# A change to a kernel

A Trainium2 kernel in raw Bass. Each change is traced through the code before it is run; then its result is given, and at the end why.

## The inputs

From the reference program:

~~~python
D_MODEL = 1024
BATCH = 1
SEQ = 256
DEPTH = 2
N_MIXERS = 4
RMS_EPS = 1e-6
HEAD_DIM = 64
N_BUCKETS = 32
MAX_DISTANCE = 1024
N_BIAS_HEADS = D_MODEL // HEAD_DIM
POOL_WINDOWS = (2, 4, 8, 16)
N_POOL_GROUPS = len(POOL_WINDOWS)
POOL_GROUP = D_MODEL // N_POOL_GROUPS
DIL_PAIRS = ((128, 1), (512, 4), (2048, 16))
DIL_HEADS = D_MODEL // HEAD_DIM
DIFF_HEADS = D_MODEL // (2 * HEAD_DIM)
Q_BLOCK = 128
GQA_Q_HEADS = D_MODEL // HEAD_DIM
GQA_KV_HEADS = 4
GQA_WINDOW = 128
D_FF = 7 * D_MODEL // 2
N_EXPERTS = 8
TOP_K = 2
kernel_name = "hybrid_interleaved_encoder"
_drawn_inputs = setup_inputs
def setup_inputs(seed: int = 0) -> dict:
    key = jax.random.key(seed)
    ks = jax.random.split(key, 24)
    f32 = jnp.float32
    def nrm(k, shape, scale):
        return jax.random.normal(k, shape, f32) * scale
    n_a = len(range(0, DEPTH, N_MIXERS))
    n_b = len(range(1, DEPTH, N_MIXERS))
    n_c = len(range(2, DEPTH, N_MIXERS))
    n_d = len(range(3, DEPTH, N_MIXERS))
    n_f = len(range(0, DEPTH, 2))
    n_m = len(range(1, DEPTH, 2))
    D = D_MODEL
    n_dil = len(DIL_PAIRS)
    gqa_cols = (GQA_Q_HEADS + 2 * GQA_KV_HEADS) * HEAD_DIM
    return {
        "x": nrm(ks[0], (BATCH, SEQ, D), 1.0),
        "rel_bias": nrm(ks[1], (N_BUCKETS, N_BIAS_HEADS), 0.5),
        "norm_mix": 1.0 + nrm(ks[2], (DEPTH, D), 0.1),
        "norm_ffn": 1.0 + nrm(ks[3], (DEPTH, D), 0.1),
        "norm_final": 1.0 + nrm(ks[4], (D,), 0.1),
        "a_w_in": nrm(ks[5], (n_a, D, D), D ** -0.5),
        "a_w_group": nrm(ks[6], (n_a, N_POOL_GROUPS, POOL_GROUP, POOL_GROUP), POOL_GROUP ** -0.5),
        "a_scale": 1.0 + nrm(ks[7], (n_a, D), 0.1),
        "a_w_out": nrm(ks[8], (n_a, D, D), D ** -0.5),
        "b_w_in": nrm(ks[9], (n_b, D, n_dil * 3 * DIL_HEADS * HEAD_DIM), D ** -0.5),
        "b_w_out": nrm(ks[10], (n_b, DIL_HEADS * HEAD_DIM, D), (DIL_HEADS * HEAD_DIM) ** -0.5),
        "c_w_in": nrm(ks[11], (n_c, D, 3 * D), D ** -0.5),
        "c_lambda": nrm(ks[12], (n_c, 4, HEAD_DIM), 0.1),
        "c_subln": 1.0 + nrm(ks[13], (n_c, 2 * HEAD_DIM), 0.1),
        "c_w_out": nrm(ks[14], (n_c, D, D), D ** -0.5),
        "d_w_in": nrm(ks[15], (n_d, D, gqa_cols), D ** -0.5),
        "d_sink": nrm(ks[16], (n_d, GQA_Q_HEADS), 1.0),
        "d_w_out": nrm(ks[17], (n_d, GQA_Q_HEADS * HEAD_DIM, D), (GQA_Q_HEADS * HEAD_DIM) ** -0.5),
        "f_w_gate_up": nrm(ks[18], (n_f, D, 2 * D_FF), D ** -0.5),
        "f_w_down": nrm(ks[19], (n_f, D_FF, D), D_FF ** -0.5),
        "m_router": nrm(ks[20], (n_m, D, N_EXPERTS), D ** -0.5),
        "m_w_gate_up": nrm(ks[21], (n_m, N_EXPERTS, D, 2 * D_FF), D ** -0.5),
        "m_w_down": nrm(ks[22], (n_m, N_EXPERTS, D_FF, D), D_FF ** -0.5),
    }
def setup_inputs(seed=0):
    import zlib
    import numpy as np
    out = dict(_drawn_inputs(seed))
    spreads = {}
    factors = {}
    for name, (base, spread) in spreads.items():
        noise = np.random.default_rng([zlib.crc32(name.encode()), seed]).standard_normal(out[name].shape)
        drawn = base * np.exp(spread * noise) if base else spread * noise
        out[name] = __import__('jax').numpy.asarray(drawn.astype(out[name].dtype))
    for name, factor in factors.items():
        out[name] = (out[name] * factor).astype(out[name].dtype)
    return out
~~~

## The kernel

This version passes the check below. Parts that the changes do not touch are left out, as marked.

~~~python
import functools
from contextlib import ExitStack
import concourse.bass as bass
from concourse import mybir
P = 128
RAW = 9
HI = 4
CUT = 3
OVER_RAW = 7
MORE = 2
D = 1024
S = 256
NT = S // P
KD = D // P
# ... lines 15 to 20 left out
E = 8
CAP = 128
HALF_CAP = 64
LOW = 4
OVER = 4
ITEMS = E + OVER
EPS = 1e-6
# ... lines 28 to 42 left out
T_ATT = T_FFN + FFN_TILES
HALF_TILES = 20
T_MOE = T_ATT + 2 * HALF_TILES
# ... lines 46 to 49 left out
def count(i, per, plus=0):
    if isinstance(i, int):
        return i * per + plus
    register, step, first = i
    return register * (step * per) + (first * per + plus)
# ... lines 55 to 58 left out
def encoder(nc, x_in, rel_bias, gains_t, norm_ffn, norm_final, a_w_in, a_w_group, a_scale, a_w_out,
            b_w_in, b_w_out, f_w_gate_up, f_w_down, m_router, m_w_gate_up, m_w_down,
            c_ident, c_pool, c_bucket, c_band, c_class, c_tri, c_iota, c_tab, c_dump, out):
    with ExitStack() as ctx:
        sem = lambda name: ctx.enter_context(nc.semaphore(name))
        psum = lambda name: ctx.enter_context(nc.psum_tensor(name, [P, 512], F32))
        arena_bytes = (nc.sbuf_usable_end - nc.sbuf_base - 64) // 64 * 64
        arena = ctx.enter_context(nc.sbuf_tensor("arena", [P, arena_bytes // 4], F32))
        top = [nc.sbuf_base - arena_bytes]
        limit = nc.sbuf_base
        def place(name, shape, dt, parts=P):
            n = 4
            for s in shape:
                n *= s
            t = nc.alloc_sbuf_tensor_at(name, [parts] + list(shape), dt, offset=top[0])
            top[0] += (n + 31) // 32 * 32
            assert top[0] <= limit, (name, top[0] - limit)
            return t
        at_raw = top[0]
        raw = place("raw", [RAW, 2048], F32)
        top[0] = at_raw
        wlo = place("wlo", [RAW, 2048], F32R)
# ... lines 81 to 83 left out
        gain = place("gain", [2, D], F32)
        end_gain, top[0] = top[0], at_gain
        biasrev = place("biasrev", [2, 2, 2, S], F32)
        assert top[0] <= end_gain
        top[0] = end_gain
        gainT = place("gainT", [4, KD], F32)
        at_xT = top[0]
        xTh = place("xTh", [KD, S], F32R)
        xTl = place("xTl", [KD, S], F32R)
        ident = place("ident", [P], F32)
        band = place("band", [NT, S], F32)
        classes = place("classes", [2, P], F32)
        tri = place("tri", [2, P], F32)
# ... lines 97 to 107 stand in the diff
        rsum = place("rsum", [2, 2], F32)
# ... lines 109 to 113 left out
        hn = place("hn", [NT, D], F32)
        phase = top[0]
        top[0] = at_hn
        probsT = place("probsT", [2, 2, 512], F32)
        top[0] = phase
# ... lines 119 to 127 left out
        top[0] = phase
# ... lines 129 to 132 left out
        top[0] = phase
# ... lines 134 to 137 left out
        oTh = place("oTh", [4, S], F32R)
# ... lines 139 to 151 stand in the diff
        at_h = top[0]
        squares = place("squares", [NT, D], F32)
        top[0] = at_h
# ... lines 155 to 160 left out
        sel = place("sel", [NT, P], F32R)
# ... lines 162 to 172 left out
        end_moe, top[0] = top[0], at_y
# ... lines 174 to 179 stand in the diff
        tsilu = place("tsilu", [2, 256], F32)
        th = place("th", [2, 256], F32)
        fold = place("fold", [HALF_CAP], F32)
        route = place("route", [128], F32)
        placed = place("placed", [64], F32)
        spots = place("spots", [5, 64], F32)
        top[0] = end_moe
        G, U, T, X, Y0, Y1, S0, S1 = (psum(n) for n in ("bG", "bU", "bT", "bX", "bY0", "bY1", "bS0", "bS1"))
        toep_dram = nc.dram_tensor("toeplitz", (HEADS, 512), F32, kind="Internal").ap()
        hn_dram = nc.dram_tensor("normed", (S, D), F32, kind="Internal").ap()
        acc_dram = nc.dram_tensor("summed", (S + P, D), F32, kind="Internal").ap()
        x_in_done = [sem("x_in_done0"), sem("x_in_done1")]
        first_full, first_hi, first_lo = [sem(f"first_full{b}") for b in range(4)], sem("first_hi"), sem("first_lo")
# ... lines 193 to 199 stand in the diff
        ms_done, std_done, hn_done = sem("ms_done"), sem("std_done"), sem("hn_done")
        rstd_done, x_sum, sq_done = sem("rstd_done"), sem("x_sum"), sem("sq_done")
        rdiag_done, rcols_psum, rcols_done = sem("rdiag_done"), sem("rcols_psum"), sem("rcols_done")
        tx_psum, tx_hi, tx_lo = sem("tx_psum"), sem("tx_hi"), sem("tx_lo")
# ... lines 204 to 211 left out
        bias_ready = sem("bias_ready")
# ... lines 213 to 225 stand in the diff
        selT_psum, selT_ready = sem("selT_psum"), sem("selT_ready")
# ... lines 227 to 231 left out
        C_IDENT, C_GAINT, C_BUCKET, C_RELB, C_POOL, C_SCALE, C_BAND, C_CLASS, C_TRI, C_IOTA, C_ROUTER, C_GAIN3, C_GAIN4, C_TAB, C_DUMP = range(15)
# ... lines 233 to 278 left out
        def load_x(engine, a, kh):
            sl = slice(kh * 512, kh * 512 + 512)
            engine.dma_start(x[a % 2 * 64:a % 2 * 64 + 64, a // 2, sl],
                             x_in[0].rearrange("(m a) d -> a m d", a=4)[a][:, sl]).then_inc(x_in_done[kh], 16)
        def in_order(t, item):
# ... lines 284 to 290 stand in the diff
        for t in range(T_MOE + E * FFN_TILES):
# ... lines 292 to 308 left out
        def used_count(t, item, depth):
            if isinstance(item, int):
                return max(in_order(t, item) - depth + 1, 0)
            return count(item, FFN_TILES, max(t - depth + 1, T_MOE))
# ... lines 313 to 319 stand in the diff
        def make_hi(act, t, item=0):
# ... lines 321 to 325 left out
        def make_lo(dve, t, item=0):
            r, h = slots(t, item)
            dve.wait_ge(hi_done, count(item, FFN_TILES, t + 1))
            nc.vector.tensor_tensor(wlo_of(r), raw_of(r), whi[:, h].bitcast(F32), ALU.subtract).then_inc(lo_done, 1)
# ... lines 330 to 339 left out
        def mm3(pe, dst, a, b, start, stop):
            pe.matmul(dst, a[0], b[0], start=start, stop=False)
            pe.matmul(dst, a[1], b[0], start=False, stop=False)
            return pe.matmul(dst, a[0], b[1], start=False, stop=stop)
# ... lines 344 to 435 left out
        def _(pool):
# ... lines 437 to 440 left out
            for h in range(HEADS):
# ... lines 442 to 446 left out
                for qt in range(2):
# ... lines 448 to 452 left out
                    for g in range(2):
                        last = nc.gpsimd.tensor_tensor(
# ... lines 455 to 473 stand in the diff
                pool.wait_ge(from_ready, n + 1)
                rows = slice(0, HALF_CAP if n % 2 == 0 else P)
                nc.gpsimd.indirect_dma_start(e_tok[rows], None, hn_dram,
                                             bass.IndirectOffsetOnAxis(from_rows[rows, 0:1], 0)).then_inc(e_full, 16)
# ... lines 478 to 493 left out
        def _(pe):
# ... lines 495 to 507 left out
            def dense(t0, xh, xl, kbs, banks, after=(), amid=None):
                done = 0
                for n, ks in enumerate(kbs):
# ... lines 511 to 518 left out
                    mm.then_inc(tile_used, 1)
                    if n < len(after):
                        after[n]()
            KH = [range(0, 4), range(4, 8)]
            def spare(count, rows, cols):
                for _ in range(count):
                    pe.matmul(S1[:], rows, cols.rearrange("p k s -> p (k s)"), start=True, stop=True)
            pe.wait_ge(spare_zero, 2)
            spare(16, yTh[:, 0, 0:P], mixTh[:, 0:2])
            pe.wait_ge(c_in[C_IDENT], 16)
            turn_x(0, 0)
            spare(6, yTh[:, 0, 0:P], mixTh[:, 0:2])
            pe.wait_ge(tx_lo, 2)
# ... lines 532 to 617 left out
            for half in range(2):
# ... lines 619 to 642 left out
                for s in range(9):
# ... lines 644 to 649 left out
                    if half == 1 and s == 0:
                        pe.wait_ge(x_sum, 5)
# ... lines 652 to 654 left out
                    for kh in range(2):
                        tile_ready(t0 + 2 * s + kh)
                        for cb in range(4):
                            if n == 0 and kh == 0 and cb == 2:
                                turn_x(2, 1)
                            if half == 1 and s == 0 and kh == 0 and cb == 2:
# ... lines 661 to 666 stand in the diff
                            for b in range(4):
                                kb = 4 * kh + b
# ... lines 669 to 672 left out
                        if n == 0 and kh == 0:
                            pe.wait_ge(tx_lo, 12)
# ... lines 675 to 711 left out
                pe.wait_ge(o_lo, 4 * half + 4)
                project(0, 0, [3])
                project(0, 1, [3]).then_inc(tile_used, 1)
                project(1, 1, range(4))
# ... lines 716 to 758 stand in the diff
                mm.then_inc(ix_psum, 1)
            def turn_tokens(n):
                width = HALF_CAP if n % 2 == 0 else P
                pe.wait_ge(e_full, 16 * n + 16)
                for b, bank in enumerate((G, U)):
                    for kk in range(4):
                        kb = 4 * b + kk
                        mm = pe.transpose(bank[:, kk * P:kk * P + width], e_tok[0:width, kb * P:kb * P + P],
                                          ident[0:width, 0:width])
                    mm.then_inc(ga_psum, 1)
            def hidden_block(rows, c, by_half=False):
# ... lines 770 to 778 stand in the diff
# ... lines 779 to 790 left out
            def spread(h, banks):
                for part, y in enumerate((yh, yl)):
# ... lines 793 to 799 stand in the diff
                        mm = mm3(pe, backward(banks[s], 0, 512), (xh[:, kb], xl[:, kb]), wblk_backward(T_MOE + t, blk, n),
                                 start=kb == 0, stop=stop)
                    mm.then_inc(tile_used, 1)
                def turn(j):
                    bank = (T, X)[j % 2]
# ... lines 805 to 807 left out
# ... lines 808 to 821 stand in the diff
                    amid(g)
# ... lines 823 to 840 left out
            def half_item(n, k, amid=lambda g: None, late=lambda: None, by_half=False, before_down=lambda: None):
# ... lines 842 to 848 left out
                def turn(j):
# ... lines 850 to 854 left out
                    for part, rows in enumerate((gate_rows(j), up_rows(j))):
                        for c in range(4):
# ... lines 857 to 870 stand in the diff
                    amid(g)
# ... lines 872 to 891 left out
            def ahead_of(n):
                def amid(g):
                    if g == 1 and n == 0:
                        pe.wait_ge(tab_ready, 1)
                        idx_rows(0)
                    if g == PAIRS:
                        pe.wait_ge(pick_ready, n + 2)
                        if n >= 1:
# ... lines 900 to 906 stand in the diff
                full_item(2 * r + 2, r + 1, **ahead_of(2 * r + 2))
            def last_amid(g):
# ... lines 909 to 920 left out
# ... lines 921 to 931 stand in the diff
# ... lines 932 to 937 left out
        def _(act):
            def load_const(ns):
                for n in ns:
                    act.dma_start(*CONST[n]).then_inc(c_in[n], 16)
            def copy(dst, src, s, scale=1.0):
                return nc.scalar.activation(dst, src, ACT.Copy, scale=scale).then_inc(s, 1)
            def root(n):
                nc.scalar.activation(small[:, 9:10], ident[:, 0:1], ACT.Sqrt)
                if n == 0:
                    act.wait_ge(x_in_done[0], 64)
                act.wait_ge(*((x_in_done[1], 64) if n == 0 else (x_final, 1) if n == 4 else (x_sum, (2, 4, 8)[n - 1])))
                nc.scalar.activation((hn, squares)[n >= 3][:, 1], x[:, 1], ACT.Square, accum_out=ss[:, 1:2]).then_inc(sq_done, 1)
                act.wait_ge(ms_done, n + 1)
                nc.scalar.activation(std, ms, ACT.Sqrt).then_inc(std_done, 1)
            def cut_x(n, kh):
                for b, bank in ((0, G), (1, U)) if kh == 0 else ((2, T), (3, X)):
                    act.wait_ge(tx_psum, 4 * n + b + 1)
                    for kk in range(2):
                        kb = 2 * b + kk
                        last = nc.scalar.activation(xTh[:, kb], bank[:, kk * S:kk * S + S], ACT.Copy,
                                                    scale=gainT[:, n, kb:kb + 1])
                    last.then_inc(tx_hi, 1)
            def ahead(t):
                make_hi(act, t + CUT)
# ... lines 962 to 1027 left out
            for t in range(DOWN, FFN_TILES):
                ahead(T_FFN + t)
                if t == DOWN:
                    for tb in range(NT):
                        act.wait_ge(ht_psum, NT * (SLABS - 1) + tb + 1)
                        copy(dTh[:, KF - 4:KF, tb], (T, X)[tb][:].rearrange("p (c t) -> p c t", c=4), ht_hi)
# ... lines 1034 to 1041 stand in the diff
                t0 = T_ATT + half * HALF_TILES
                def exps(h):
                    act.wait_ge(logit_done, half * HH + h + 1)
# ... lines 1045 to 1080 left out
                    load_const((C_TAB, C_DUMP))
# ... lines 1082 to 1109 stand in the diff
                    else:
                        copy(eTh[:, 4 * b:4 * b + 4].rearrange("p k t -> p (k t)"), bank[:], ga_hi)
            def y_scaled(n, summed, h):
                act.wait_ge(tile_used, count(n, FFN_TILES, T_MOE + FFN_TILES))
# ... lines 1114 to 1116 left out
            def y_split(n, h, tiles=FFN_TILES):
                act.wait_ge(tile_used, count(n, FFN_TILES, T_MOE + tiles))
# ... lines 1119 to 1122 left out
            def full_item(n, k, y_cut, late=lambda: None, alone=False, amid=lambda g: None):
                def ahead(*tiles):
                    for t in tiles:
                        if not alone or t + CUT < FFN_TILES:
                            make_hi(act, T_MOE + t + CUT, n)
                def silu(j):
                    last_tile = 8 * (j // 2) + 4 if j < 2 * PAIRS else SINGLE + 2
                    act.wait_ge(tile_used, count(n, FFN_TILES, T_MOE + last_tile))
                    act.wait_ge(h_ready, count(k, SLABS, PAIRS0 + max(j - 1, 0)))
                    nc.scalar.activation(gate_rows(j), (G, S0)[j % 2][:], ACT.Silu).then_inc(silu_done, 1)
                def hidden_hi(j):
                    act.wait_ge(ht_psum, count(k, SLABS, PAIRS0 + j + 1))
                    copy(hTh[:, 4 * j:4 * j + 4].rearrange("p c t -> p (c t)"), (T, X)[j % 2][:], ht_hi)
                for g in range(PAIRS):
                    t, a, b = 8 * g, 2 * g, 2 * g + 1
                    ahead(t, t + 1, t + 2)
                    if g >= 1:
                        hidden_hi(a - 2)
                    ahead(t + 3)
                    amid(g)
                    silu(a)
                    if g >= 1:
                        hidden_hi(a - 1)
                    ahead(t + 4)
                    silu(b)
                    ahead(t + 5, t + 6, t + 7)
                ahead(SINGLE, SINGLE + 1)
                silu(SLABS - 1)
                hidden_hi(SLABS - 3)
                ahead(SINGLE + 2, SINGLE + 3)
                hidden_hi(SLABS - 2)
                ahead(DOWN, DOWN + 1, DOWN + 2, DOWN + 3, DOWN + 4)
                hidden_hi(SLABS - 1)
                ahead(DOWN + 5, DOWN + 6)
                late()
                ahead(*range(DOWN + 7, DOWN + 14))
                y_cut(0)
                y_cut(1)
            def half_item(n, k, y_cut, late=lambda: None, by_half=False, amid=lambda g: None):
                def ahead(*tiles):
                    for t in tiles:
                        if not by_half or t + CUT < FFN_TILES:
                            make_hi(act, T_MOE + t + CUT, n)
# ... lines 1166 to 1245 left out
            def last_split(h):
                if h == 0:
                    act.wait_ge(acc_done, 48 + 48 * LOW - 32)
                y_split(E - 1, h, DOWN + DT * h + DT)
# ... lines 1250 to 1260 stand in the diff
                    def over_split(h):
# ... lines 1262 to 1268 left out
            act.wait_ge(rstd_done, 5)
            act.wait_ge(hn_done, 5)
            copy(hn[:, 1], hn[:, 1], out_ready[1], scale=rstd[:, 1:2])
        @block.vector
        def _(dve):
            links, sums = [0], [0]
            def link(ins):
                links[0] += 1
                ins.then_inc(chain, 1)
                dve.wait_ge(chain, links[0])
            def stats(n, between=lambda: None):
                link(nc.vector.tensor_tensor_reduce((hn, squares)[n >= 3][:, 0], x[:, 0], x[:, 0], 1.0, 0.0, ALU.mult, ALU.add,
                                                    accum_out=ss[:, 0:1]))
                dve.wait_ge(sq_done, n + 1)
                nc.vector.tensor_scalar(ms, ss, 1.0 / D, EPS, ALU.mult, ALU.add).then_inc(ms_done, 1)
                between()
                dve.wait_ge(std_done, n + 1)
                nc.vector.reciprocal(rstd, std).then_inc(rstd_done, 1)
                dve.wait_ge(rstd_done, n + 1)
            def lo(dst, src, hi, s):
                return nc.vector.tensor_tensor(dst, src, hi.bitcast(F32), ALU.subtract).then_inc(s, 1)
            def cut_x(n, kh):
                for b, bank in ((0, G), (1, U)) if kh == 0 else ((2, T), (3, X)):
                    dve.wait_ge(tx_hi, 4 * n + b + 1)
                    for kk in range(2):
                        kb = 2 * b + kk
                        last = nc.vector.scalar_tensor_tensor(xTl[:, kb], bank[:, kk * S:kk * S + S], gainT[:, n, kb:kb + 1],
                                                              xTh[:, kb].bitcast(F32), ALU.mult, ALU.subtract)
                    last.then_inc(tx_lo, 1)
            def ahead(t):
                make_lo(dve, t + CUT)
# ... lines 1300 to 1381 left out
            stats(2)
            for tb in range(NT):
# ... lines 1384 to 1391 stand in the diff
                    g, kind = divmod(s, 3)
                    if half == 0 and s == 0:
                        dve.wait_ge(rcols_psum, 1)
                        nc.vector.tensor_copy(rcols[:], S1[:, 0:S]).then_inc(rcols_done, 1)
                        dve.wait_ge(rcols_done, 1)
                    ahead(t0 + 2 * s)
                    if kind < 2:
                        dve.wait_ge(tile_used, t0 + 2 * s + 2)
# ... lines 1400 to 1436 left out
                ahead(t0 + 17)
# ... lines 1438 to 1462 stand in the diff
            nc.vector.tensor_tensor(gap[:, 0:2], two(best)[:, :, 1], two(best)[:, :, 0], ALU.subtract).then_inc(gap_done, 1)
# ... lines 1464 to 1467 left out
            dve.wait_ge(c_in[C_IOTA], 16)
            first, second = picked, gatev
            for tb in range(NT):
                sl = slice(tb * 8, tb * 8 + 8)
                nc.vector.tensor_scalar(first[:, sl], iota[:, P:P + 8], idxf[:, 2 * tb:2 * tb + 1], None, ALU.is_equal)
# ... lines 1473 to 1482 stand in the diff
            link(nc.vector.tensor_tensor(places[:, E:2 * E], Y1[:, E:2 * E], totals[:, 0:E], ALU.add))
            held, keys, order, caps, off, off2 = (route[:, 8 * i:8 * i + 8] for i in range(6))
# ... lines 1485 to 1489 left out
                last.then_inc(pick_ready, 1)
# ... lines 1491 to 1499 stand in the diff
                dve.wait_ge(e_done, 1)
# ... lines 1501 to 1573 left out
            def slot_rows(n, summed):
                if n == 0:
                    dve.wait_ge(ix_psum, 1)
                    nc.vector.tensor_copy(got[:, 0:4], Y0[:, 0:4]).then_inc(slot_step, 1)
# ... lines 1578 to 1580 left out
                nc.vector.scalar_tensor_tensor(got[:, 4:5], got[:, 1:2], dump[:, 1:2], got[:, 0:1], ALU.mult,
                                               ALU.add).then_inc(slot_step, 1)
                dve.wait_ge(slot_step, 2 * n + 2)
# ... lines 1584 to 1590 stand in the diff
                           eTh[:, ks, 0:HALF_CAP], ga_lo)
# ... lines 1592 to 1598 left out
            def add_item(h, banks, psum, added, column):
                dve.wait_ge(sc_psum, psum)
# ... lines 1601 to 1619 left out
                def ahead(*tiles):
                    for t in tiles:
                        if not alone or t + CUT < FFN_TILES:
                            make_lo(dve, T_MOE + t + CUT, n)
                        amid(t)
# ... lines 1625 to 1659 left out
                def ahead(*tiles):
                    for t in tiles:
                        if not by_half or t + CUT < FFN_TILES:
                            make_lo(dve, T_MOE + t + CUT, n)
                        amid(t)
# ... lines 1665 to 1735 left out
            with dve.Fori(0, OVER) as m:
                with dve.If(m < m_last):
# ... lines 1738 to 1745 stand in the diff
                    full_item((m, 1, E), (m, 1, LOW), y_cut=functools.partial(y_low, (m, 1, E)), alone=True)
                    add_item(0, (S0, S1), count(over, 2, 3), count(over, 2, 2), one((m, 1, E)))
                with dve.Else():
                    dve.nop()
            dve.wait_ge(sc_psum, m_last * 2 + 2)
            dve.wait_ge(x_added, m_last * 2 + 1)
            for tb in (1, 0):
                sl = x[:, tb, 512:D]
                nc.vector.scalar_tensor_tensor(sl, (S0, S1)[tb][:], gate_item[:, tb, one((m_last, 1, E - 1))], sl,
                                               ALU.mult, ALU.add).then_inc(x_final, 1)
# ... lines 1756 to 1765 left out
        lo = np.clip(pos - w // 2, 0, S)
# ... lines 1767 to 1809 left out
~~~

## The check

Each version is built for the chip and then run in the instruction-level simulator with its race detector on. The run must end, and the outputs must be finite and agree with the reference within bounds. A version can fail by a data race, a semaphore race, a deadlock, NaN or inf, wrong values, a read of memory that it has not written, or a refusal by the build. The simulator fills memory that was never written with NaN and refuses most reads of bytes that still belong to an earlier tile. The race detector takes semaphore waits and drains, with what follows from them, as order. Queue order serves between TensorE's matmuls and transposes, except in the row-tile case below; on another engine it does not order a compute instruction's write after an earlier compute instruction's read, whatever the distance. It also counts as data races, when nothing orders them, two engines on one PSUM bank and 32-partition quadrant, reads included; two matmuls from different row tiles of one tiling mode into one bank and quadrant; and two Pool instructions in which different Q7 cores both read or both write the same 16 partitions, the cores being counted from each operand's start partition. A wait on an engine's compute instruction covers its earlier compute instructions. Most reads of SBUF or PSUM bytes last written under another tensor's name are refused, padding included.

## Change 1, to the kernel above

~~~diff
--- before.py
+++ after.py
@@ -97,11 +97,9 @@
         iota = place("iota", [2 * P + 16], F32)
         scaleT = place("scaleT", [KD], F32)
         router = place("router", [KD, E], F32)
-        routh = place("routh", [KD, E], F32R)
-        routl = place("routl", [KD, E], F32R)
+        routg = place("routg", [KD, E], F32)
         rdiag = place("rdiag", [NT, P], F32)
         rcols = place("rcols", [S], F32)
-        logitsT = rcols[0:E, :]
         small = place("small", [16], F32)
         ss, ms, std, rstd = (small[:, 2 * i:2 * i + 2] for i in range(4))
         nmin = place("nmin", [2, 2], F32)
@@ -139,13 +137,9 @@
         oTl = place("oTl", [4, S], F32R)
         bias = place("bias", [4, 2, 512], F32)
         top[0] = phase
-        at_hnh = top[0]
-        hnh = place("hnh", [NT, D], F32R)
-        hnl = place("hnl", [NT, D], F32R)
-        end_hnl, top[0] = top[0], at_hnh
+        at_more = top[0]
         raw_more = place("raw_more", [MORE, 2048], F32)
-        assert top[0] == end_hnl
-        top[0] = at_hnh
+        top[0] = at_more
         wlo_more = place("wlo_more", [MORE, 2048], F32R)
         eTh = place("eTh", [KD, P], F32R)
         eTl = place("eTl", [KD, P], F32R)
@@ -174,6 +168,8 @@
         y_out = place("y_out", [D], F32)
         e_tok = place("e_tok", [D], F32)
         top[0] = at_xT
+        xT = place("xT", [KD, S], F32)
+        top[0] = at_xT
         mbuf_odd = place("mbuf_odd", [2, 512], F32)
         gate_rows = lambda j: (mbuf, mbuf_odd)[j % 2][:, 0]
         up_rows = lambda j: (mbuf, mbuf_odd)[j % 2][:, 1]
@@ -193,7 +189,7 @@
         spare_zero = sem("spare_zero")
         c_in = [sem(f"const{i}") for i in range(15)]
         raw_full = [sem(f"raw_full{i}") for i in range(RAW + MORE)]
-        back_full, back_hi, back_lo = sem("back_full"), sem("back_hi"), sem("back_lo")
+        back_full = sem("back_full")
         over_full = [sem(f"over_full{i}") for i in range(OVER_RAW)]
         hi_done, lo_done, tile_used = sem("hi_done"), sem("lo_done"), sem("tile_used")
         chain = sem("chain")
@@ -213,13 +209,13 @@
         qk_done, logit_done, exp_done, prob_done = sem("qk_done"), sem("logit_done"), sem("exp_done"), sem("prob_done")
         pT_psum, pT_sb = sem("pT_psum"), sem("pT_sb")
         pv_done, o_hi, o_lo = sem("pv_done"), sem("o_hi"), sem("o_lo")
-        hnh_done, hnl_done = sem("hnh_done"), sem("hnl_done")
-        rt_hi, rt_lo = sem("rt_hi"), sem("rt_lo")
-        lt_psum, lt_sb = sem("lt_psum"), sem("lt_sb")
+        hn_scaled, sq_left, router_gained = sem("hn_scaled"), sem("sq_left"), sem("router_gained")
+        xt_act, xt_dve = sem("xt_act"), sem("xt_dve")
         logits_psum, gap_done, e_done, sel_ready = sem("logits_psum"), sem("gap_done"), sem("e_done"), sem("sel_ready")
         rank_psum, ids_ready = sem("rank_psum"), sem("ids_ready")
         pick_ready, tab_ready = sem("pick_ready"), sem("tab_ready")
         ga_psum, ga_hi, ga_lo = sem("ga_psum"), sem("ga_hi"), sem("ga_lo")
+        gd_psum, gd_hi, gd_lo = sem("gd_psum"), sem("gd_hi"), sem("gd_lo")
         ix_psum, slot_ready, from_ready = sem("ix_psum"), sem("slot_ready"), sem("from_ready")
         slot_step = sem("slot_step")
         hn_out, e_full, acc_done, x_back = sem("hn_out"), sem("e_full"), sem("acc_done"), sem("x_back")
@@ -284,7 +280,7 @@
             return t + item * FFN_TILES
         T_MORE = -(-T_MOE // RAW) * RAW
         def ring(t):
-            return t % RAW if t < T_MORE else (t - T_MORE) % (RAW + MORE)
+            return t % RAW if t < T_MORE else (t - T_MORE + RAW) % (RAW + MORE)
         fills = [0] * (RAW + MORE)
         filled, before_it = [], []
         owner = [None] * (RAW + MORE)
@@ -313,7 +309,7 @@
         def free_count(t, item):
             if isinstance(item, int):
                 last = before_it[in_order(t, item)]
-                return T_MOE + 1 if last is None else last + 1
+                return T_MOE - 1 if last is None else last + 1
             return used_count(t, item, OVER_RAW)
         raw_of = lambda r: raw[:, r] if r < RAW else raw_more[:, r - RAW]
         wlo_of = lambda r: wlo[:, r] if r < RAW else wlo_more[:, r - RAW]
@@ -455,19 +451,17 @@
                             to[:, S + g * P:S + g * P + P].rearrange("p (a m) -> p a m", a=2), rev(2 * qt, 2),
                             classes[:, g].rearrange("p (a m) -> p a m", a=2), ALU.add)
                 last.then_inc(bias_ready, 1)
-            pool.wait_ge(x_sum, 8)
             pool.wait_ge(c_in[C_GAIN3], 16)
-            for tb in range(NT):
-                nc.gpsimd.tensor_tensor(hn[:, tb], x[:, tb], gain[:, 0], ALU.mult).then_inc(hn_done, 1)
-            pool.wait_ge(hnh_done, 2)
-            pool.wait_ge(hnl_done, 2)
-            for tb in range(NT):
-                nc.gpsimd.tensor_scalar(hn[:, tb], hn[:, tb], rstd[:, tb:tb + 1], None, ALU.mult).then_inc(hn_done, 1)
-            for tb in range(NT):
-                pool.wait_ge(hn_done, 3 + tb)
-                pool.dma_start(hn_dram[tb * P:tb * P + P, :], hn[:, tb]).then_inc(hn_out, 16)
+            for h in range(2):
+                pool.wait_ge(x_sum, 7 + h)
+                sl = slice(h * 512, h * 512 + 512)
+                for tb in range(NT):
+                    nc.gpsimd.tensor_tensor(hn[:, tb, sl], x[:, tb, sl], gain[:, 0, sl], ALU.mult).then_inc(hn_done, 1)
             for r in range(NT + 1):
                 pool.dma_start(acc_dram[r * P:r * P + P, :], x[:, r % NT]).then_inc(acc_done, 16)
+            for tb in range(NT):
+                pool.wait_ge(hn_scaled, tb + 1)
+                pool.dma_start(hn_dram[tb * P:tb * P + P, :], hn[:, tb]).then_inc(hn_out, 16)
             pool.wait_ge(hn_out, 32)
             summed = 48
             for n in range(E - 1):
@@ -661,6 +655,7 @@
                                 pe.wait_ge(x_sum, 6)
                             if n == 0 and kh == 1 and cb == 2:
                                 pe.wait_ge(rdiag_done, 1)
+                                pe.wait_ge(c_in[C_TRI], 16)
                                 for tb in range(NT):
                                     mm = pe.matmul(S1[:, tb * P:tb * P + P], tri[:, 1], rdiag[:, tb], start=True, stop=True)
                                 mm.then_inc(rcols_psum, 1)
@@ -716,43 +711,39 @@
                 if half == 1:
                     turn_x(3, 0)
                 project(1, 0, [3]).then_inc(tile_used, 1)
-            spare(6, oTh[:, 0, 0:P], oTh[:, 2:4])
+            def route(kbs):
+                for kb in kbs:
+                    for tb in range(NT):
+                        mm = pe.matmul(S0[:, tb * E:tb * E + E], xT[:, kb, tb * P:tb * P + P], routg[:, kb],
+                                       start=kb == 0, stop=kb == KD - 1, skip_group_check=True)
+                return mm
+            pe.wait_ge(router_gained, 1)
+            pe.wait_ge(xt_act, 2)
+            route(range(0, 4))
             turn_x(3, 1)
             spare(2, oTh[:, 0, 0:P], oTh[:, 2:4])
-            pe.wait_ge(rt_lo, 1)
-            pe.wait_ge(tx_lo, 14)
-            for kb in range(KD):
-                if kb == KD // 2:
-                    pe.wait_ge(tx_lo, 16)
-                mm = mm3(pe, Y0[0:E, 0:S], (routh[:, kb], routl[:, kb]), (xTh[:, kb], xTl[:, kb]),
-                         start=kb == 0, stop=kb == KD - 1)
-            mm.then_inc(lt_psum, 1)
-            spare(8, oTh[:, 0, 0:P], oTh[:, 2:4])
-            pe.wait_ge(lt_sb, 1)
-            for tb in range(NT):
-                mm = pe.transpose(Y0[:, tb * E:tb * E + E], logitsT[:, tb * P:tb * P + P], ident[0:E, 0:E])
-            mm.then_inc(logits_psum, 1)
+            pe.wait_ge(xt_act, 3)
+            route(range(4, 6))
+            pe.wait_ge(xt_dve, 1)
+            route(range(6, 8)).then_inc(logits_psum, 1)
             spare(8, oTh[:, 0, 0:P], oTh[:, 2:4])
             pe.wait_ge(c_in[C_TRI], 16)
             pe.wait_ge(sel_ready, 1)
             chosen = tiny[:, 4, :]
             pe.matmul(Y1[:, 0:2 * E], tri[:, 0], chosen, start=True, stop=True)
             pe.matmul(Y1[:, 2 * E:4 * E], tri[:, 1], chosen, start=True, stop=True).then_inc(rank_psum, 1)
-            def gather(n, rounds, high=hnh, low=hnl):
-                for r in rounds:
-                    bank, src = (G, U, T, X)[r], (high, low)[r // 2]
-                    for kk in range(4):
-                        kb = r % 2 * 4 + kk
+            def gather(rows):
+                for r, bank in enumerate((G, U, T, X)):
+                    for kk in range(2):
+                        kb = 2 * r + kk
                         for tb in range(NT):
-                            mm = pe.matmul(bank[:, kk * P:kk * P + P], src[:, tb, kb * P:kb * P + P], sel[:, tb, :],
-                                           start=tb == 0, stop=tb == NT - 1)
-                    mm.then_inc(ga_psum, 1)
+                            mm = pe.matmul(bank[:, kk * P:kk * P + P], rows[:, tb, kb * P:kb * P + P],
+                                           sel[:, tb, :].bitcast(F32), start=tb == 0, stop=tb == NT - 1)
+                    mm.then_inc(gd_psum, 1)
             spare(6, oTh[:, 0, 0:P], oTh[:, 2:4])
-            pe.wait_ge(hnh_done, 2)
+            pe.wait_ge(hn_scaled, 2)
             pe.wait_ge(pick_ready, 1)
-            gather(0, (0, 1))
-            pe.wait_ge(hnl_done, 2)
-            gather(0, (2, 3))
+            gather(hn)
             def idx_rows(n):
                 for tb in range(NT):
                     mm = pe.matmul(Y0[:, 0:4], sel[:, tb, :], tab[:, tb, one(n), :], start=tb == 0, stop=tb == NT - 1)
@@ -770,9 +761,13 @@
                 if by_half:
                     return rows[:, c * P:c * P + P]
                 return rows.rearrange("p (i q b) -> p i b q", i=2, b=2)[:, c // 2, c % 2]
-            def third_wait(n):
-                pe.wait_ge(ga_hi, count(n, 2, 2))
-                pe.wait_ge(ga_lo, count(n, 2, 2))
+            def tokens_ready(n, q, direct=None):
+                if direct is not None:
+                    pe.wait_ge(gd_hi, count(direct, 4, q + 1))
+                    pe.wait_ge(gd_lo, count(direct, 4, q + 1))
+                elif q % 2 == 0:
+                    pe.wait_ge(ga_hi, 2 * n - 1 + q // 2)
+                    pe.wait_ge(ga_lo, 2 * n - 1 + q // 2)
             def blocks_of(t, by_half):
                 if t < SINGLE:
                     q = t % 4
@@ -793,7 +788,7 @@
                     for tb in (1, 0):
                         mm = pe.matmul(banks[tb][:], selT[:, tb], y[:, h * 512:h * 512 + 512], start=part == 0, stop=part == 1)
                 mm.then_inc(sc_psum, 1)
-            def full_item(n, k, amid=lambda g: None, late=lambda: None, before_down=lambda: None):
+            def full_item(n, k, amid=lambda g: None, late=lambda: None, before_down=lambda: None, direct=None):
                 def product(t, xh, xl, banks):
                     tile_ready(T_MOE + t, n)
                     for s, blk, kb, stop in blocks_of(t, False):
@@ -808,14 +803,12 @@
                     for c in range(4):
                         mm = pe.transpose(bank[:, c * P:c * P + P], hidden_block(up_rows(j), c), ident[:])
                     mm.then_inc(ht_psum, 1)
-                pe.wait_ge(ga_hi, count(n, 2, 1))
-                pe.wait_ge(ga_lo, count(n, 2, 1))
                 for g in range(PAIRS):
                     if g >= 1:
                         pe.wait_ge(silu_done, count(k, SLABS, PAIRS0 + 2 * g))
                     for q in range(4):
-                        if g == 0 and q == 2:
-                            third_wait(n)
+                        if g == 0:
+                            tokens_ready(n, q, direct)
                         product(8 * g + q, eTh, eTl, (G, S0))
                         if g >= 1 and q in (1, 2):
                             turn(2 * g - 3 + q)
@@ -857,14 +850,12 @@
                             to = slice(part * 256 + c * HALF_CAP, part * 256 + (c + 1) * HALF_CAP)
                             mm = pe.matmul(bank[:, to], hidden_block(rows, c, by_half), fold[:], start=True, stop=True)
                     mm.then_inc(jt_psum, 1)
-                pe.wait_ge(ga_hi, count(n, 2, 1))
-                pe.wait_ge(ga_lo, count(n, 2, 1))
                 for g in range(PAIRS):
                     if g >= 1:
                         pe.wait_ge(gate_copied, count(k, SLABS, 2 * g))
                     for q in range(4):
-                        if g == 0 and q == 2:
-                            third_wait(n)
+                        if g == 0:
+                            tokens_ready(n, q)
                         product(8 * g + q, eTh, (G, S0))
                         if g >= 1 and q in (1, 2):
                             turn(2 * g - 3 + q)
@@ -900,7 +891,7 @@
                             pe.wait_ge(y_hi, 2 * n)
                         idx_rows(n + 1)
                 return dict(amid=amid, late=lambda: turn_tokens(n), before_down=lambda: pe.wait_ge(from_ready, n + 1))
-            full_item(0, 0, **ahead_of(0))
+            full_item(0, 0, direct=0, **ahead_of(0))
             pe.wait_ge(fold_ready, 1)
             for r in range(LOW - 1):
                 half_item(2 * r + 1, r, **ahead_of(2 * r + 1))
@@ -921,11 +912,10 @@
             with pe.Fori(0, OVER) as m:
                 with pe.If(m < m_last):
                     pe.wait_ge(pick_ready, count((m, 1, 0), 1, E + 1))
-                    pe.wait_ge(back_hi, count((m, 1, 0), 1, 1))
-                    pe.wait_ge(back_lo, count((m, 1, 0), 1, 1))
-                    gather(0, range(4), *(wlo[:, r].rearrange("p (t d) -> p t d", t=NT) for r in (OVER_RAW + 1, OVER_RAW)))
+                    pe.wait_ge(back_full, count((m, 1, 0), 16, 16))
+                    gather(raw[:, OVER_RAW].rearrange("p (t d) -> p t d", t=NT))
                     pe.wait_ge(x_added, count((m, 1, 0), 2, 2))
-                    full_item((m, 1, E), (m, 1, LOW), last_amid)
+                    full_item((m, 1, E), (m, 1, LOW), last_amid, direct=(m, 1, 1))
                     pe.wait_ge(selT_ready, count((m, 1, 0), 1, 2))
                     for h in range(2):
                         pe.wait_ge(y_lo, count((m, 1, 0), 2, 3 + h))
@@ -1034,8 +1024,6 @@
                 if t == FFN_TILES - 2:
                     cut_x(2, 0)
             cut_x(2, 1)
-            act.wait_ge(c_in[C_ROUTER], 16)
-            copy(routh[:], router[:], rt_hi)
             root(2)
             act.wait_ge(rstd_done, 3)
             for half in range(2):
@@ -1082,28 +1070,39 @@
                 ahead(t0 + 18)
                 if half == 0:
                     ahead(t0 + 19)
-            cut_x(3, 0)
-            cut_x(3, 1)
-            root(3)
+            nc.scalar.activation(small[:, 9:10], ident[:, 0:1], ACT.Sqrt)
+            act.wait_ge(x_sum, 7)
+            for tb in range(NT):
+                last = nc.scalar.activation(squares[:, tb, 0:512], x[:, tb, 0:512], ACT.Square, accum_out=small[:, 12 + tb:13 + tb])
+            last.then_inc(sq_left, 1)
+            for b, bank in enumerate((G, U, T)):
+                act.wait_ge(tx_psum, 12 + b + 1)
+                copy(xT[:, 2 * b:2 * b + 2].rearrange("p k s -> p (k s)"), bank[:], xt_act)
+                if b == 1:
+                    ahead(T_MOE - 1)
+            act.wait_ge(x_sum, 8)
+            for tb in range(NT):
+                last = nc.scalar.activation(squares[:, tb, 512:D], x[:, tb, 512:D], ACT.Square, accum_out=ss[:, tb:tb + 1])
+            last.then_inc(sq_done, 1)
+            act.wait_ge(ms_done, 4)
+            nc.scalar.activation(std, ms, ACT.Sqrt).then_inc(std_done, 1)
             act.wait_ge(rstd_done, 4)
+            act.wait_ge(hn_done, 4)
             for tb in range(NT):
-                act.wait_ge(hn_done, tb + 1)
-                copy(hnh[:, tb], hn[:, tb], hnh_done, scale=rstd[:, tb:tb + 1])
+                copy(hn[:, tb], hn[:, tb], hn_scaled, scale=rstd[:, tb:tb + 1])
             act.wait_ge(gap_done, 1)
             for tb in range(NT):
                 last = nc.scalar.activation(tiny[:, 1, tb:tb + 1], tiny[:, 0, tb:tb + 1], ACT.Exp, scale=rstd[:, tb:tb + 1])
             last.then_inc(e_done, 1)
-            ahead(T_MOE - 1)
-            def cut_tokens(psum):
+            nc.scalar.activation(small[:, 10:11], ident[:, 0:1], ACT.Silu)
+            def cut_tokens(direct):
                 for r, bank in enumerate((G, U, T, X)):
-                    act.wait_ge(ga_psum, psum + r + 1)
-                    copy((eTh, eTl)[r // 2][:, r % 2 * 4:r % 2 * 4 + 4].rearrange("p k t -> p (k t)"), bank[:],
-                         (ga_hi, ga_lo)[r // 2])
+                    act.wait_ge(gd_psum, count(direct, 4, r + 1))
+                    copy(eTh[:, 2 * r:2 * r + 2].rearrange("p k t -> p (k t)"), bank[:, 0:2 * P], gd_hi)
             cut_tokens(0)
-            nc.scalar.activation(small[:, 10:11], ident[:, 0:1], ACT.Silu)
             def cut_next(n, half):
                 for b, bank in enumerate((G, U)):
-                    act.wait_ge(ga_psum, count(n, 2, 5 + b))
+                    act.wait_ge(ga_psum, 2 * n + 1 + b)
                     if half:
                         copy(eTh[:, 4 * b:4 * b + 4, 0:HALF_CAP], bank[:].rearrange("p (k t) -> p k t", k=4)[:, :, 0:HALF_CAP],
                              ga_hi)
@@ -1250,11 +1249,9 @@
             half_item(E - 1, LOW - 1, last_split, by_half=True, amid=last_amid)
             with act.Fori(0, OVER) as m:
                 with act.If(m < m_last):
-                    act.wait_ge(back_full, count((m, 1, 0), 16, 16))
-                    copy(wlo[:, OVER_RAW + 1], raw[:, OVER_RAW], back_hi)
                     for t in range(CUT):
                         make_hi(act, T_MOE + t, (m, 1, E))
-                    cut_tokens(count((m, 1, 0), 4, 2 * E + 2))
+                    cut_tokens((m, 1, 1))
                     def over_amid(g):
                         if g == 0:
                             turned_sel(count((m, 1, 0), 1, 2))
@@ -1384,8 +1381,9 @@
                 last = nc.vector.tensor_scalar(rdiag[:, tb], ident[:], rstd[:, tb:tb + 1], None, ALU.mult)
             last.then_inc(rdiag_done, 1)
             ahead(T_ATT - 1)
-            dve.wait_ge(rt_hi, 1)
-            lo(routl[:], router[:], routh[:], rt_lo)
+            dve.wait_ge(c_in[C_ROUTER], 16)
+            nc.vector.tensor_tensor(routg[:], router[:], bass.AP(gainT[:].tensor, 3 * KD, [[4 * KD, P], [1, KD], [0, E]]),
+                                    ALU.mult).then_inc(router_gained, 1)
             for half in range(2):
                 t0 = T_ATT + half * HALF_TILES
                 for s in range(9):
@@ -1438,25 +1436,27 @@
                 cut_o(HH // 2 - 1)
                 dve.wait_ge(tile_used, t0 + 19)
                 add_x(0, (G, U))
-                if half == 0:
-                    ahead(t0 + 18)
+                ahead(t0 + 18)
                 dve.wait_ge(tile_used, t0 + 20)
                 add_x(1, (Y0, Y1))
                 if half == 0:
                     ahead(t0 + 19)
-            cut_x(3, 0)
-            cut_x(3, 1)
-            def logits_to_sbuf():
-                dve.wait_ge(lt_psum, 1)
-                nc.vector.tensor_copy(logitsT, Y0[0:E, 0:S]).then_inc(lt_sb, 1)
-            stats(3, logits_to_sbuf)
+            dve.wait_ge(tx_psum, 16)
+            nc.vector.tensor_copy(xT[:, 6:8].rearrange("p k s -> p (k s)"), X[:]).then_inc(xt_dve, 1)
+            dve.wait_ge(sq_left, 1)
+            link(nc.vector.tensor_scalar(small[:, 14:16], small[:, 12:14], 1.0 / D, EPS, ALU.mult, ALU.add))
+            dve.wait_ge(sq_done, 4)
+            nc.vector.scalar_tensor_tensor(ms, ss, 1.0 / D, small[:, 14:16], ALU.mult, ALU.add).then_inc(ms_done, 1)
+            dve.wait_ge(std_done, 4)
+            nc.vector.reciprocal(rstd, std).then_inc(rstd_done, 1)
+            dve.wait_ge(rstd_done, 4)
             gap, ex, gates, chosen, picked, gatev = (tiny[:, i, :] for i in (0, 1, 2, 4, 5, 6))
             logs, best, idxf = tiny[:, 7, :], tiny[:, 8, :], tiny[:, 9, 0:4]
             places, over_place, full, kth, mask = (tiny[:, i, :] for i in (10, 11, 12, 13, 14))
             eid, totals = tiny[:, 3, :], tiny[:, 15, :]
             two = lambda t: t.rearrange("p (t e) -> p t e", e=E)
             dve.wait_ge(logits_psum, 1)
-            link(nc.vector.tensor_copy(logs, Y0[:, 0:2 * E]))
+            link(nc.vector.tensor_copy(logs, S0[:, 0:2 * E]))
             for tb in range(NT):
                 last = nc.vector.max(best[:, tb * 8:tb * 8 + 8], logs[:, tb * 8:tb * 8 + 8])
             link(last)
@@ -1473,10 +1473,6 @@
                 last = nc.vector.tensor_scalar(second[:, sl], iota[:, P:P + 8], idxf[:, 2 * tb + 1:2 * tb + 2], None, ALU.is_equal)
             link(last)
             nc.vector.tensor_tensor(chosen, first, second, ALU.add).then_inc(sel_ready, 1)
-            def tokens_cut(tb):
-                dve.wait_ge(hnh_done, tb + 1)
-                nc.vector.scalar_tensor_tensor(hnl[:, tb], hn[:, tb], rstd[:, tb:tb + 1], hnh[:, tb].bitcast(F32),
-                                               ALU.mult, ALU.subtract).then_inc(hnl_done, 1)
             dve.wait_ge(rank_psum, 1)
             nc.vector.tensor_copy(places[:, 0:E], Y1[:, 0:E])
             link(nc.vector.tensor_copy(totals, Y1[:, 2 * E:4 * E]))
@@ -1491,9 +1487,12 @@
             full_slots, half_slots = iota[:, 0:P], iota[:, P + 8:2 * P + 8]
             of_item = lambda tb, n: rank_item[:, tb, one(n)]
             pick(lambda tb, n: ranks[:, tb * 8:tb * 8 + 1], 0, full_slots)
-            tokens_cut(0)
-            tokens_cut(1)
-            ahead(T_MOE - 2)
+            def cut_tokens(direct):
+                for r, bank in enumerate((G, U, T, X)):
+                    dve.wait_ge(gd_hi, count(direct, 4, r + 1))
+                    f = lambda t: t[:, 2 * r:2 * r + 2].rearrange("p k t -> p (k t)")
+                    lo(f(eTl), bank[:, 0:2 * P], f(eTh), gd_lo)
+            cut_tokens(0)
             ahead(T_MOE - 1)
             def gates_by_expert():
                 nc.vector.tensor_tensor(fold[:], ident[:, 0:HALF_CAP], ident[:, HALF_CAP:P], ALU.add).then_inc(fold_ready, 1)
@@ -1584,7 +1583,7 @@
                 nc.vector.tensor_scalar(to_rows[:, 0:1], got[:, 4:5], dump[:, 0:1], None, ALU.add).then_inc(slot_ready, 1)
             def cut_next(n, half):
                 for b, bank in enumerate((G, U)):
-                    dve.wait_ge(ga_hi, count(n, 2, 3 + b))
+                    dve.wait_ge(ga_hi, 2 * n + 1 + b)
                     ks = slice(4 * b, 4 * b + 4)
                     if half:
                         lo(eTh[:, ks, HALF_CAP:P], bank[:].rearrange("p (k t) -> p k t", k=4)[:, :, 0:HALF_CAP],
@@ -1738,8 +1737,6 @@
                     over = (m, 1, 0)
                     dve.wait_ge(selT_psum, count(over, 1, 1))
                     pick(of_item, (m, 1, E), full_slots)
-                    dve.wait_ge(back_hi, count(over, 1, 1))
-                    lo(wlo[:, OVER_RAW], raw[:, OVER_RAW], wlo[:, OVER_RAW + 1], back_lo)
                     for t in range(CUT):
                         make_lo(dve, T_MOE + t, (m, 1, E))
                     add_item(1, (S0, S1), count(over, 2, 2), count(over, 2, 1), one((m, 1, E - 1)))
~~~

### Trace

1. The hunks in order, without judgement.
   - `routh`, `routl` and `logitsT` go; `routg` [KD,E] F32 comes.
   - `hnh`/`hnl` go; `raw_more`/`wlo_more` stay at `phase`.
   - `xT` [KD,S] F32 is placed at `at_xT`, over `xTh`.
   - Semaphores: `back_hi`, `back_lo`, `hnh_done`, `hnl_done`, `rt_*`, `lt_*` go; `hn_scaled`, `sq_left`, `router_gained`, `xt_act`, `xt_dve`, `gd_*` come.
   - `ring` starts the enlarged ring at slot 9; `free_count` falls from T_MOE+1 to T_MOE-1 for an unused slot.
   - Pool: `hn` is built by halves, the scaling moves to ACT, and the `hn_dram` stores wait on `hn_scaled`.
   - PE: adds a C_TRI wait; `route` makes the logits directly in S0; `gather` is one fp32 pass over G, U, T, X; `tokens_ready` replaces `third_wait`.
   - The overflow loop gathers straight from `raw[:, OVER_RAW]`.
   - ACT: squares by halves, `xT` copies, `hn` scaling, `cut_tokens`, shifted `ga_psum` counts.
   - DVE: `routg`, the `xT` copy of X, a split mean square, logits read from S0, `cut_tokens` with `gd_lo`.

2. Placement of `xT`. It takes 8*256*4 = 8192 bytes at `at_xT`, exactly the bytes of `xTh`. The names that follow there are `mbuf_odd` 4096, `tsilu` 2048, `th` 2048, then `fold` and `route` from byte 8192, over `xTl`. Could `route` or `fold` damage `xT` during routing? No: they start where it ends. `xT` is written by ACT (kb 0-5) and DVE (kb 6-7) under its own name before PE reads it. `mbuf_odd` is written only by expert work, behind `tile_used` increments that PE makes after `route`.

3. `xT` handshakes. ACT copies G, U, T with `xt_act` 1, 2, 3; DVE copies X with `xt_dve` 1. PE waits `xt_act` 2 for kb 0-3, 3 for kb 4-5, `xt_dve` 1 for kb 6-7. Each bank holds kb 2b and 2b+1, as `bank[:, kk * S:...]` of the old `cut_x` had it. The later `gather` overwrites these banks only after those waits, so their readers are finished. Closed.

4. `routg`. DVE multiplies `router` by a broadcast of gainT row 3: offset 3*KD, partition step 4*KD, kb step 1, expert step 0. The partition step is one row of `gainT` (4*8 elements), as the Trainium skill's SBUF page requires of dim 0. PE waits `router_gained` 1. Unscaled x times gained router gives logits without rstd, and the exp still applies `scale=rstd`. The algebra agrees.

5. `route` and the written bits. The lines are `for kb in kbs: for tb in range(NT): ... pe.matmul(S0[:, tb * E:tb * E + E], ..., start=kb == 0, stop=kb == KD - 1, skip_group_check=True)`. Both tb outputs lie in bank S0, columns 0-7 and 8-15, all 128 partitions. By hand:
   - kb=0, tb=0: start. The bits of all of S0 are cleared, columns 0-7 are written with kb 0 and their bits are set.
   - kb=0, tb=1: start. Is only columns 8-15 cleared? The Trainium skill's PSUM page says a `first_mm` clears the bits of the whole 2 KiB bank over the written quadrants. The bits of 0-7 are now clear, and 8-15 are written and set.
   - kb=1, tb=0: no start, bit clear in 0-7. The matmul overwrites, so the kb 0 product is lost.
   - kb=1, tb=1: bit set in 8-15, it adds correctly.
   - kb=4: both sets of bits are set, both add. kb=7: the same.

   Result: tokens 0-127 get logits summed over features 128-1023 only; tokens 128-255 are right. Could something between restore the term? `turn_x(3, 1)` fills T and X, since its four kb go through the banks ACT and DVE then read, and `spare` writes S1. Neither puts the kb 0 product into S0. `skip_group_check=True` only removes a check on the open groups; it does not alter `start`.

6. Contrast with `gather`: there tb is the inner loop of one output region, `start=tb == 0, stop=tb == NT - 1`, so a group ends before the next starts in the bank. A later start clears bits only of a completed sum, whose data stay. Sound. `rows` and `sel.bitcast(F32)` are both fp32.

7. Stats. ACT puts the first-half sums in `small[:,12:14]` and raises `sq_left`; DVE makes `small[:,14:16]` = sum/D+EPS with a link, then `ms = ss/D + small[14:16]` after `sq_done` 4. EPS enters once. std and rstd follow with counts 4. Correct.

8. `hn`. Pool makes four products, `hn_done` 1..4; ACT waits 4 and `rstd_done` 4, scales in place, and the stores wait `hn_scaled` 1 and 2. The old pool code also raised `hn_done` four times, so the final wait of 5 stands. `probsT` shares the bytes: x_sum 7 follows tile_used t0+19, which PE reaches after `o_lo` 4*half+4, hence after the PV matmuls. Closed.

9. Does the early `squares` write race with `project(1, 0, [3])` reading `oTh`/`oTl`? `squares` starts at phase + 16384 + 8192 = 24576. The lines placing the buffers before `oTh` are left out. The old spare matmuls read `oTh` beside the old squares write with no order, so `oTh` is clear of it; for `oTl` the printed lines do not decide. This stays a small uncertainty.

10. Rings. With T_MORE a multiple of 9, tile T_MORE takes slot 9, T_MORE+1 slot 10, T_MORE+2 slot 0; slots 9 and 10 wait tile_used T_MOE-1. ACT issues `ahead(T_MOE - 1)` once, between the U and T copies; DVE issues `ahead(t0+18)`, then `ahead(T_MOE - 1)` after `cut_tokens`. Every tile keeps one hi and one lo, in order. No cycle appears: PE's route waits depend on transposes already issued.

11. Counts. Item 0 uses `gd_*` 1..4. `turn_tokens(0)` raises `ga_psum` to 1 and 2; `cut_next` waits 2n+1+b = 1, 2; item 1 waits 2n-1+q//2 = 1 and 2. Overflow m=0: `count((m,1,1),4,r+1)` = 5..8, after 4 from item 0. They agree. `gather` there reads the fp32 raw slot under the tensor `raw`, after `back_full` 16.

12. Effect of step 5. Half the tokens lose one eighth of the logit sum, about a third of a logit's standard deviation. Many gates change, and where two experts are close the top-2 choice changes. Everything remains finite and defined: the S0 columns are written, and any choice gives valid ranks. The output error is far beyond rounding.

13. Forecast. The fault of step 5 is certain on every schedule, since PE issue order is fixed, and it shows only in the comparison with the reference. The possible overlap in step 9 is unproven. No deadlock, count mismatch or illegal operand was found. The run should end with finite but wrong values.

Verdict before the run: it gives wrong values (chance of passing: 4 in 100).

### Result

The version deadlocked.

~~~text
DeadlockException: Deadlock detected!
simulate(): machine quiescent with 7 timeline(s) still parked — deadlock:
  The program has branches, so an instruction said to be still to come may never run.
  Core 0: PE is stuck at I-16690 (FusedRegOps, just before kernel.py:337): gd_lo (Sem207) is 4 and must be >= 5. Everything found on this core that adds to it has run; DVE I-14789 (TensorTensor, kernel.py:1286) is the last in program order.
  Core 0: DVE is stuck at I-16059 (TensorTensor, kernel.py:325): hi_done (Sem143) is 431 and must be >= 432. ACT I-13810 (Activation, kernel.py:321) adds 1 on each pass of its loop, and ACT is stuck in that loop at I-13842; 41 more instructions would add to it.
  Core 0: PL is stuck at I-2862 (EventSemaphore, just before kernel.py:486): x_final (Sem230) is 0 and must be >= 1. DVE I-16299 (TensorScalarPtr, kernel.py:1751) would add 1, but comes 120 instructions after I-16059, where DVE is stuck; 1 more instruction would add to it.
  Core 0: SP is stuck at I-16651 (FusedRegOps, just before kernel.py:378): tile_used (Sem145) is 427 and must be >= 428. PE I-10938 (Matmult, kernel.py:339) would add 1, but comes 12 instructions after I-16690, where PE is stuck; 41 more instructions would add to it.
  Core 0: ACT is stuck at I-13842 (Activation, kernel.py:321): tile_used (Sem145) is 427 and must be >= 428. PE I-10938 (Matmult, kernel.py:339) would add 1, but comes 12 instructions after I-16690, where PE is stuck; 41 more instructions would add to it.
~~~

## Trying a fix

PE waits in the overflow loop for `gd_lo` 5 while it is 4. `direct=(m, 1, 1)` makes `tokens_ready` ask for `4*m + 5` to `4*m + 8`, but on DVE the only printed call is `cut_tokens(0)`, which gives 1 to 4. The change removed the loop's `back_lo` work and put nothing in its place, though ACT did get `cut_tokens((m, 1, 1))`. `tile_used` 427, `hi_done` 431 and `x_final` 0 follow from the halted PE. The repair has to supply four low-part cuts per pass on DVE, before its `full_item`, which needs PE's tiles. After `add_item(1, ...)` they also leave PE's `x_added` wait undelayed. Step 5's cleared bits in `route` are a separate fault behind this one; only the first matmul into `S0` may start.

~~~diff
--- before.py
+++ after.py
@@ -716,5 +716,5 @@
                     for tb in range(NT):
                         mm = pe.matmul(S0[:, tb * E:tb * E + E], xT[:, kb, tb * P:tb * P + P], routg[:, kb],
-                                       start=kb == 0, stop=kb == KD - 1, skip_group_check=True)
+                                       start=kb == 0 and tb == 0, stop=kb == KD - 1, skip_group_check=True)
                 return mm
             pe.wait_ge(router_gained, 1)
@@ -1741,4 +1741,5 @@
                         make_lo(dve, T_MOE + t, (m, 1, E))
                     add_item(1, (S0, S1), count(over, 2, 2), count(over, 2, 1), one((m, 1, E - 1)))
+                    cut_tokens((m, 1, 1))
                     full_item((m, 1, E), (m, 1, LOW), y_cut=functools.partial(y_low, (m, 1, E)), alone=True)
                     add_item(0, (S0, S1), count(over, 2, 3), count(over, 2, 2), one((m, 1, E)))
~~~

Each overflow pass now raises `gd_lo` by 4, after `gd_hi`, and neither engine waits on the other in a circle. In `route` the one start clears the whole bank; the first write to columns 8 to 15 finds clear bits and overwrites, then both halves add. No memory or new semaphore is needed. The risk is a race that the deadlock hid, around the refill of `raw` in the overflow loop, since those lines are partly left out. Chance of passing: 71 in 100.

The patched version passed the check.

The run confirms that the two hunks together pass, on the simulator and not on a chip. The second hunk, the `cut_tokens` call, cures the deadlock by supplying the missing data and increments. No run tested the `route` hunk alone, so its need rests on the written-bits rule. Nothing the change set out to do is given up. By the printed lines the new call could also stand just before `add_item(1, ...)`, since PE's gather and ACT's copies, for which it waits, do not need that addition; this order was not run.

## Why change 1 failed

The deciding rule comes from the code and the message: a wait needs an increment. Before the change, ACT's `cut_tokens` wrote both `eTh` and `eTl` and raised both `ga_hi` and `ga_lo`, so one call per trip served both halves. The Trainium skill's page on debugging hangs names unsatisfiable semaphore waits as a cause, so a chip entering that branch would hang too (not run).

The trace in hindsight. Step 11 went wrong. It set down "Overflow m=0: `count((m,1,1),4,r+1)` = 5..8, after 4 from item 0. They agree." Those are only wait targets. It assumed that DVE raises `gd_lo` as ACT raises `gd_hi`.

Step 1 had already left out the last hunk's removals from DVE's branch, and no step asked what took their place. Setting ACT's call in the loop beside DVE's branch shows the missing producer. Step 13's "No deadlock" fell with it, and so did its forecast that the run should end with finite but wrong values, which the verdict repeats.

Step 5 still stands by the skill's PSUM page: the second `start` in `S0` clears the first group's bits. The failing run stopped before any output comparison, so it did not test that fault. The patched version does not have it: the `start` at `tb` 0 clears the bank once, and `tb` 1 overwrites where the bits are clear.

To carry over. When a change moves half of a shared helper's stores and increments to another engine, list every call site of the old helper, runtime loops included, and find where the new engine makes the same stores and increments for each. Matching wait targets do not show that anyone raises the semaphore.
